# A change to a kernel

A Trainium2 kernel in raw Bass. Each change is traced through the code before it is run; then its result is given, and at the end why.

## The inputs

From the reference program:

~~~python
D_MODEL = 1024
BATCH = 1
SEQ = 256
DEPTH = 1
CHUNK = 64
D_CONV = 512
CONV_WIDTH = 31
N_HEADS = 8
HEAD_DIM = 64
D_ATTN = N_HEADS * HEAD_DIM
D_MIX = D_CONV + D_ATTN
Q_BLOCK = 128
D_FF = 2816
EPS = 1e-6
N_IN = 2 * D_CONV + 3 * D_ATTN + N_HEADS
DEPTH_2 = 2
PLE_DIM = 256
N_A_LAYERS = DEPTH_2 // 2
N_B_LAYERS = DEPTH_2 - N_A_LAYERS
GDN_HEADS = 8
GDN_HEAD_DIM = 128
GDN_WIDTH = GDN_HEADS * GDN_HEAD_DIM
CONV_WIDTH_2 = 4
GDN_CHUNK = 64
SB_HEADS = 8
SB_HEAD_DIM = 128
SB_WIDTH = SB_HEADS * SB_HEAD_DIM
SB_BLOCK = 128
FFN_HIDDEN = -(-8 * D_MODEL // (3 * 256)) * 256
_drawn_inputs = setup_inputs
def setup_inputs(seed=0):
    out = dict(first_inputs(seed))
    for name, value in second_inputs(seed + 1).items():
        if name != "x":
            out[name + "_2"] = value
    return out
def setup_inputs(seed=0):
    import zlib
    import numpy as np
    out = dict(_drawn_inputs(seed))
    spreads = {}
    factors = {'conv_ln_b': 4.036,
     'ffn2_norm': 3.006,
     'ln_mix_2': 3.091,
     'ln_ffn_2': 3.456,
     'ln_ple_2': 8.0,
     'gdn_norm_2': 5.851,
     'kv_norm_2': 5.529,
     'k_norm_2': 8.0,
     'sb_q_norm_2': 8.0}
    for name, (base, spread) in spreads.items():
        noise = np.random.default_rng([zlib.crc32(name.encode()), seed]).standard_normal(out[name].shape)
        drawn = base * np.exp(spread * noise) if base else spread * noise
        out[name] = __import__('jax').numpy.asarray(drawn.astype(out[name].dtype))
    for name, factor in factors.items():
        out[name] = (out[name] * factor).astype(out[name].dtype)
    return out
~~~

## The kernel

This version passes the check below. Parts that the changes do not touch are left out, as marked.

~~~python
from contextlib import ExitStack
import math
import concourse.bass as bass
from concourse import mybir
F32 = mybir.dt.float32
F32R = mybir.dt.float32r
ALU = mybir.AluOpType
ACT = mybir.ActivationFunctionType
AX_X = mybir.AxisListType.X
P = 128
EPS = 1e-6
BIG = 1e30
def build_program(nc, a, out):
    SEQ, D = a["x"].shape[1:]
    NT = SEQ // P
# ... lines 16 to 20 left out
    TAPS = a["conv_w"].shape[1]
# ... lines 22 to 25 left out
    HG = H2 // 4
# ... lines 27 to 32 left out
    PE_TAPS = 6
# ... lines 34 to 88 left out
    with ExitStack() as ctx:
# ... lines 90 to 92 left out
        def sem(name):
            if name not in made:
                made[name] = ctx.enter_context(nc.semaphore(name))
            return made[name]
# ... lines 97 to 107 left out
        bank = [ctx.enter_context(nc.psum_tensor(f"bank{i}", [P, 512], F32)) for i in range(8)]
# ... lines 109 to 113 left out
        with ExitStack() as lent:
            core_hi, core_lo = (lent.enter_context(nc.sbuf_tensor(n, [P, KD * SEQ], F32)) for n in ("core_hi", "core_lo"))
        xThi = sb("xThi", [P, KD, SEQ], F32R)
        xTlo = sb("xTlo", [P, KD, SEQ], F32R)
# ... lines 118 to 130 left out
        attn_gain = sb("attn_gain", [P, DC])
        forget_b = sb("forget_b", [P, H1])
        narrow = sb("narrow", [P, KD, 24])
        narrow_m = sb("narrow_m", [P, KD, 2, H1], F32R)
        narrow_g = sb("narrow_g", [P, KD, 2, 2 * H2], F32R)
        fold_m = sb("fold_m", [2 * H1, H1])
        fold_g = sb("fold_g", [4 * H2, 2 * H2])
        a_log = sb("a_log", [P, H2])
        dt_bias = sb("dt_bias", [P, H2])
        head_gain = sb("head_gain", [P, 3, P])
        GDNG, KG, QG = range(3)
        def region(always, *turns):
            got = []
            with ExitStack() as phase:
                got += [phase.enter_context(nc.sbuf_tensor(n, s, d)) for n, s, d in always]
                for specs in turns:
                    with ExitStack() as turn:
                        got += [turn.enter_context(nc.sbuf_tensor(n, s, d)) for n, s, d in specs]
            return got
        hThi, hTlo, hnat, silu, p_in, pThi, pTlo, pp, gate_s, row_chan, row_tap, row_tap4 = region(
            [("hThi", [P, KF, SEQ], F32R), ("hTlo", [P, KF, SEQ], F32R),
             ("hnat", [P, 2, NT, 256], F32), ("silu", [P, 2, NT, 256], F32)],
            [("p_in", [P, NT, PLE], F32), ("pThi", [P, 2, SEQ], F32R), ("pTlo", [P, 2, SEQ], F32R),
             ("pp", [P, NT, D], F32), ("gate_s", [P, NT, D], F32)],
            [("row_chan", [CT, P], F32), ("row_tap", [TAPS, DC], F32), ("row_tap4", [W4, QKV * P], F32)])
        (u, gs, y, a_nat, ln_row, qz, kz, v1, mask1, mask_r, ident_r, diag, zf, zfe, lf, cumx, p2, pT1, nmx, rsum, rinv, yA,
         yst, yms, yrs, y_nat, flT, c_sums, c_nmean, c_ssq, c_var, c_rstd) = region([
            ("u", [P, CT, PAD + SEQ], F32), ("gs", [P, CT, SEQ], F32), ("y", [P, CT, SEQ], F32),
            ("a_nat", [P, NT, DC], F32), ("ln_row", [P, 3, DC], F32),
            ("qz", [P, H1, SEQ], F32), ("kz", [P, H1, SEQ], F32), ("v1", [P, NT, DC], F32),
            ("mask1", [P, P], F32), ("mask_r", [P, P], F32R), ("ident_r", [P, P], F32R), ("diag", [P, CT * PE_TAPS, P], F32),
            ("zf", [P, NT, H1], F32), ("zfe", [P, NT, H1], F32),
            ("lf", [P, NT, H1], F32), ("cumx", [P, NT, H1 // 2, D1 + 1], F32),
            ("p2", [P, 2, 384], F32), ("pT1", [P, 2, 384], F32), ("nmx", [P, H1, NT], F32),
            ("rsum", [P, NT, H1], F32), ("rinv", [P, NT, H1], F32), ("yA", [P, NT, DC], F32),
            ("yst", [P, NT], F32), ("yms", [P, NT], F32), ("yrs", [P, NT], F32),
            ("y_nat", [P, NT, DC], F32), ("flT", [2 * H1, SEQ], F32), ("c_sums", [P, NT], F32), ("c_nmean", [P, NT], F32),
            ("c_ssq", [P, 2, NT], F32), ("c_var", [P, 2, NT], F32), ("c_rstd", [P, 2, NT], F32)])
# ... lines 169 to 175 stand in the diff
             ("dg", [P, 4, P], F32), ("dec", [P, 4, P], F32), ("AT", [P, HG, 4, P], F32),
# ... lines 177 to 183 stand in the diff
            ("vs", [P, NT, D], F32), ("kn", [P, NT, D], F32), ("xThi2", [P, KD, SEQ], F32R), ("xTlo2", [P, KD, SEQ], F32R),
            ("skT", [P, H2, SEQ], F32), ("sqT", [P, H2, SEQ], F32), ("sab", [P, H2, 384], F32), ("sq_s", [P, D], F32),
            ("smask", [P, 384], F32), ("sbig", [P, P], F32),
            ("neg_tri", [P, P], F32), ("neg_one", [P, P], F32), ("kss", [P, 2, NT, H2], F32), ("kms", [P, 2, NT, H2], F32),
            ("krs", [P, 2, NT, H2], F32)])
        def units(flat, n):
            return [flat[:, i * 512:(i + 1) * 512].rearrange("p (h c) -> p h c", h=4) for i in range(n)]
        flat = {name: x.rearrange("p a b -> p (a b)") for name, x in
                (("xs", xs[:]), ("u4", u4[:]), ("y4", y4[:]))}
        v0, c0, c1, x0, qk1 = (units(v_or_TU, HG), units(core_hi, 2 * HG), units(core_lo, HG), units(flat["xs"], 2 * HG),
                               units(flat["y4"], HG))
        A_, QK = [AT[:, g] for g in range(HG)] + x0[:HG], [QKT[:, g] for g in range(HG)] + qk1
        U, T = x0[HG:] + c0[:HG], [dg[:]] + c0[HG:] + c1[:1]
        Y = [flat["u4"][:, i * 256:(i + 1) * 256] for i in range(2 * HG)]
        UNITS = NT * HG
        vn = sq4[:, 0:2, :].rearrange("p a t -> p (a t)").rearrange("p (h c) -> p h c", h=4)
        vne = sq4[:, 2:4, :].rearrange("p a t -> p (a t)").rearrange("p (h c) -> p h c", h=4)
        DEC = (dec, vne)
        VN, VNE, R2, TQ = (vn, v0[0]), (vne, v0[1]), (dg, dec), units(flat["u4"], HG)
        o2 = xs
        G_, GL, ROWA, ROWQ, COL, CKS, CQS, CVN, BETA, TMP = range(10)
        raw_in = [sem(f"raw_in{i}") for i in range(RAW)]
        w_hi, w_half, w_lo, w_used = sem("w_hi"), sem("w_half"), sem("w_lo"), sem("w_used")
        def out_bank(t, h):
            return bank[(6, 7, 2, 3)[2 * t + h]]
        arrived, total = [], [0] * RAW
        for w, pieces in enumerate(slots):
            if w >= 2:
                total[w % RAW] += 16 * len(pieces)
            arrived.append(total[w % RAW])
        def ahead(follows):
            return {"up1": 3, "up2": 3, "up3": 3, "ple_g0": 4, "kv": 4, "ple_g1": 4}.get(follows, 2)
        FIRST, PIECES = 2, 4
        def split_done(w, piece=PIECES - 1):
            return PIECES * w + piece + 1 if w < FIRST else w + 1 + FIRST * (PIECES - 1)
        HALVED = sorted(first[x] + i for x in ("mix", "up1", "gdn", "up2", "ple_g0", "kv", "up3", "ple_g1")
                        for i in range(1, ahead(x)))
# ... lines 221 to 239 left out
        def _(sp):
# ... lines 241 to 289 left out
            for t in range(NT):
                for b in range(2):
                    c = slice(b * 512, (b + 1) * 512)
# ... lines 293 to 305 left out
        def _(act):
# ... lines 307 to 312 left out
            def split(n):
                while split_to[0] < min(n, NSLOT):
# ... lines 315 to 318 left out
                    act.activation(whi[w % SPLIT][:], raw[w % RAW][:], ACT.Copy).then_inc(w_hi, 1)
                    split_to[0] += 1
            def norm_sum(n, t, ready, value):
# ... lines 322 to 336 left out
                for b in range(2):
                    c = slice(b * 512, (b + 1) * 512)
                    if b:
                        act.wait_ge(ready, value)
                    ins = act.activation(junk[:, c], X[:, t, c], ACT.Square, scale=1.0 / ROOT_D, accum_out=sumsq[:, 2 * n + t, b:b + 1])
                ins.then_inc(sem("norm_ss"), 1)
            def turn_hi(name, t, dst=None, halves=range(2)):
                dst = dst or xThi
                for b in halves:
                    act.wait_ge(sem("turn_T"), 4 * turn(name) + 2 * t + b + 1)
                    act.activation(dst[:, 4 * b:4 * b + 4, t * P:(t + 1) * P],
                                   bank[4 + b][:].rearrange("p (k c) -> p k c", k=4),
                                   ACT.Copy).then_inc(sem("turn_hi"), 1)
# ... lines 350 to 364 left out
            def ffn(f):
                def hidden_hi(j):
                    act.wait_ge(sem("ffn_T"), NBLK * f + j + 1)
                    act.activation(hThi[:, 2 * j:2 * j + 2, :], bank[4 + j % 2][:].rearrange("p (k c) -> p k c", k=2),
                                   ACT.Copy).then_inc(sem("ffn_hi"), 1)
                for j in range(NBLK):
                    s = up_slot(f, j)
                    beside = f >= 2 and j == BESIDE
                    if f >= 2 and j == BESIDE - 2:
                        act.wait_ge(sem("p_T"), f - 1)
                        act.activation(pThi[:].rearrange("p k t -> p (k t)"), bank[6][:], ACT.Copy).then_inc(sem("p_hi"), 1)
                    if beside:
                        e = first[f"ple_p{f - 2}"]
                        split(e + SPLIT)
                        for t in range(NT):
                            act.wait_ge(*((sem("pp_mm0"), f - 1) if t == 0 else (w_used, e + 1)))
                            for h in range(2):
                                ins = act.activation(pp[:, t, h * 512:(h + 1) * 512], bank[6 + h][:], ACT.Copy)
# ... lines 383 to 399 left out
                    if f == 0 and j == 4:
                        act.wait_ge(sem("consts_in"), 16 * N_LOADS)
                        act.activation(narrow_m[:, :, 0, :], narrow[:, :, 0:H1], ACT.Copy)
                        act.activation(narrow_g[:, :, 0, :], narrow[:, :, H1:], ACT.Copy).then_inc(did("narrow_hi"), 1)
                split(first[f"down{f}"] + SPLIT)
                hidden_hi(NBLK - 1)
            def mixer1():
# ... lines 407 to 409 left out
                for t in range(NT):
                    ins = act.activation(a_nat[:, t, :], bank[t][:], ACT.Copy)
                ins.then_inc(did("m_a"), 1)
                act.wait_ge(*once("m_flx"))
                act.activation(flT[:], bank[6][0:2 * H1, 0:SEQ], ACT.Copy).then_inc(did("m_flT"), 1)
                def diagonals(taps):
                    for k in taps:
                        for c in range(CT):
                            ins = act.activation(diag[:, CT * k + c, :], ident[:], ACT.Copy,
                                                 scale=tap[:, c, TAPS - PE_TAPS + k:TAPS - PE_TAPS + k + 1])
# ... lines 420 to 434 left out
                for i in range(2):
                    for r in range(2):
                        rows = slice(r * D1, (r + 1) * D1)
                        ins = act.activation(qz[rows, 4 * i + r:4 * i + r + 3:2, :],
                                             bank[4 + i][rows, :].rearrange("p (c t) -> p c t", c=2), ACT.Copy, scale=D1 ** -0.5)
# ... lines 440 to 442 left out
                act.activation(cumx[:, :, :, 0], z6[:, :, :, 1], ACT.Copy)
                act.activation(cumx[:, :, :, D1], z6[:, :, :, 0], ACT.Copy).then_inc(did("m_cum_in"), 1)
                split(s + 7 + SPLIT)
                act.activation(ident_r[:], ident[:], ACT.Copy)
                act.activation(mask_r[:], mask1[:], ACT.Copy)
                diagonals(range(PE_TAPS // 2, PE_TAPS)).then_inc(did("m_diag1"), 1)
                split(s + 8 + SPLIT)
                for i in range(2):
                    for r in range(2):
                        rows = slice(r * D1, (r + 1) * D1)
                        ins = act.activation(kz[rows, 4 * i + r:4 * i + r + 3:2, :],
                                             bank[i][rows, :].rearrange("p (c t) -> p c t", c=2), ACT.Copy)
                ins.then_inc(did("m_k"), 1)
                act.wait_ge(*once("m_cumT"))
                for i in range(2):
                    for r in range(2):
                        row = slice((1 - r) * D1, (1 - r) * D1 + 1)
                        ins = act.activation(kz[row, 4 * i + r:4 * i + r + 3:2, :],
                                             bank[4 + i][row, :].rearrange("p (c t) -> p c t", c=2), ACT.Copy)
# ... lines 462 to 465 left out
                for t in range(NT):
                    ins = act.activation(v1[:, t, :], bank[2 + t][:], ACT.Copy)
                ins.then_inc(did("m_v"), 1)
                for h in range(H1 + 2):
                    if h == 3:
                        split(s + 10 + SPLIT)
                    if h < H1:
# ... lines 473 to 475 left out
                        for t in range(NT):
                            c = slice(0, P) if t == 0 else slice(P, 384)
# ... lines 478 to 480 left out
                    if h >= 2:
# ... lines 482 to 485 left out
                        act.activation(pT1[:, g % 2, :], bank[4 + g % 2][:, 0:384], ACT.Copy).then_inc(sem("at_pT"), 1)
                act.preload_act_table(ACT.Silu)
                def attention_hi(t):
                    act.wait_ge(sem("a_T"), t + 1)
                    act.activation(xThi[:, CT:KD, t * P:(t + 1) * P], bank[4 + t][:].rearrange("p (k c) -> p k c", k=4),
                                   ACT.Copy).then_inc(sem("a_hi"), 1)
# ... lines 492 to 494 left out
                for t in range(NT):
                    act.wait_ge(sem("c_T"), t + 1)
                    act.activation(y_nat[:, t, :], bank[t][:], ACT.Copy, accum_out=c_sums[:, t:t + 1]).then_inc(sem("c_sum"), 1)
# ... lines 498 to 512 left out
                for t in range(NT):
                    act.wait_ge(sem("c_outT"), t + 1)
                    act.activation(xThi[:, 0:CT, t * P:(t + 1) * P], bank[t][:].rearrange("p (k c) -> p k c", k=4),
                                   ACT.Copy).then_inc(sem("c_hi"), 1)
                split(last_group("mix_out") + SPLIT)
            def mixer2():
# ... lines 519 to 525 left out
                act.activation(abT, bank[7][0:4 * H2, 0:SEQ], ACT.Copy).then_inc(did("g_abT"), 1)
# ... lines 527 to 542 left out
                for b in range(6):
                    split(s + 2 * b + 1 + SPLIT)
                    if b == 5:
                        act.wait_ge(sem("g_ss"), 4)
                        step(act.activation(lkq[:].rearrange("p t h -> p (t h)"), bank[6][:, 0:4 * H2], ACT.Ln, bias=eps_col[:, 0:1]))
                        act.activation(lkq[:], lkq[:], ACT.Copy, scale=-0.5).then_inc(did("g_lkq"), 1)
# ... lines 549 to 551 left out
                        for g in range(HG):
                            act.wait_ge(sem("g_kn"), g + 1)
                            act.activation(knat[:, 4 * g:4 * g + 4, :].rearrange("p h c -> p (h c)"), bank[4 + g][:], ACT.Copy)\
# ... lines 555 to 558 left out
                    for i in range(2):
                        ins = act.activation(u4[:, 2 * i:2 * i + 2, PAD4:], bank[2 * (b % 2) + i][:].rearrange("p (c t) -> p c t", c=2),
                                             ACT.Copy)
                    ins.then_inc(sem("g_u"), 1)
                    if b == 1:
                        act.wait_ge(*once("g_cum"))
                        act.activation(vec[:, G_:GL + 1, :, :].rearrange("p v t h -> p (v t h)"), bank[7][:, 320:320 + 4 * H2], ACT.Copy)\
                        .then_inc(did("g_cum_in"), 1)
                        act.wait_ge(*once("g_masks"))
                        act.activation(gident_r[:], ident[:], ACT.Copy)
                        act.activation(gmask_r[:], maskT[:], ACT.Copy).then_inc(did("g_mask_r"), 1)
                    if b == 5:
                        decay(0)
                    split(s + 2 * b + 2 + SPLIT)
                    if b == 5:
                        for n in range(1, UNITS):
                            decay(n)
                    act.wait_ge(sem("g_conv"), 4 * W4 * (b + 1))
                    dst = qkT[:, 4 * b:4 * b + 4, :] if b < 4 else vT[:, 4 * (b - 4):4 * (b - 4) + 4, :]
                    ins = act.activation(dst, y4[:], ACT.Silu)
                    if b < 4:
                        step(ins)
                        if b:
                            act.wait_ge(sem("g_ss"), b)
                        act.activation(sq4[:], dst, ACT.Square).then_inc(sem("g_sq"), 1)
                    else:
                        ins.then_inc(sem("g_v"), 1)
                act.wait_ge(w_used, s + 14)
                for t in range(NT):
                    ins = act.activation(sg[:, t, 512:], bank[t][:], ACT.Copy)
                ins.then_inc(sem("g_gate"), 1)
                for n in range(UNITS, 2 * UNITS):
                    decay(n)
                split(s + 14 + SPLIT)
                act.wait_ge(sem("g_gate"), 2)
                act.activation(sg[:, :, 512:], sg[:, :, 512:], ACT.Silu).then_inc(sem("g_silu"), 1)
                act.wait_ge(*once("g_vexp"))
                for q in range(UNITS):
                    t, g = q // HG, q % HG
                    act.wait_ge(sem("g_vn"), q + 1)
                    for h in range(4):
                        ins = act.activation(bv[:, t, (4 * g + h) * P:(4 * g + h + 1) * P], bank[4 + q][:, h * P:(h + 1) * P], ACT.Copy,
                                             scale=vec[:, BETA, t, 4 * g + h:4 * g + h + 1])
# ... lines 602 to 608 stand in the diff
                    if g == HG - 1:
                        ins.then_inc(sem("g_oss"), 1)
                for g in range(HG):
                    act.wait_ge(sem("r_vn"), g + 1)
                    act.activation(VN[g][:].rearrange("p h c -> p (h c)"), bank[g][:], ACT.Copy).then_inc(sem("r_vn_in"), 1)
                for g in range(HG):
                    act.wait_ge(sem("r_S"), g + 1)
                    act.activation(S[:, 4 * g:4 * g + 4, :].rearrange("p h c -> p (h c)"), bank[4 + g][:], ACT.Copy)\
                        .then_inc(sem("r_S_in"), 1)
                for g in range(HG):
                    act.wait_ge(sem("r_o"), g + 1)
                    head_squares(0, g, lambda h: bank[2 + g][:, (h % 4) * P:(h % 4 + 1) * P])
                for g in range(HG):
                    act.wait_ge(sem("r_vn"), HG + g + 1)
                    act.activation(VN[g][:].rearrange("p h c -> p (h c)"), bank[6 + g][:], ACT.Copy).then_inc(sem("r_vn_in"), 1)
                turn_hi("gdn", 0)
                for g in range(HG):
                    act.wait_ge(sem("r_o1"), g + 1)
                    head_squares(1, g, lambda h: o2[:, 1, h * P:(h + 1) * P])
                turn_hi("gdn", 1)
                split(last_group("gdn_out") + SPLIT)
            def embed(i, m_before, n):
                norm(n, m_before, f"ple_g{i}")
                m = WIDE.index(f"ple_g{i}")
                split(last_group(f"ple_g{i}") + SPLIT)
                def gate(t):
                    for h in range(2):
                        wait_wide(act, m, t, h)
                        act.activation(gate_s[:, t, h * 512:(h + 1) * 512], out_bank(t, h)[:], ACT.Sigmoid).then_inc(sem("gate_s"), 1)
                return gate
            def mixer3(gate):
                s = first["kv"]
                def evacuate(b, dst):
                    for t in range(NT):
                        ins = act.activation(dst[:, t, (b % 2) * 512:(b % 2 + 1) * 512], bank[2 * (b % 2 if b < 4 else 0) + t][:],
                                             ACT.Copy)
                    ins.then_inc(sem("s_kqv"), 1)
# ... lines 646 to 652 left out
                def turned_heads(i, b, dst):
                    for t in range(NT):
                        act.wait_ge(sem("s_kT"), 4 * i + 2 * b + t + 1)
                        act.activation(dst[:, 4 * b:4 * b + 4, t * P:(t + 1) * P],
                                       bank[4 + t][:].rearrange("p (k c) -> p k c", k=4), ACT.Copy).then_inc(sem("s_kT_in"), 1)
                def exp_abs(heads):
# ... lines 659 to 661 left out
                    for h in heads:
                        act.wait_ge(sem("sb_abs"), h + 1)
                        act.activation(sab[:, h, :], sab[:, h, :], ACT.Exp, scale=-1.0).then_inc(sem("sb_exp"), 1)
# ... lines 665 to 711 left out
                for pair in range(H2 // 2):
# ... lines 713 to 715 left out
                    act.activation(xs[:, :, pair * 256:(pair + 1) * 256].rearrange("p t (h c) -> p h t c", h=2),
                                   z_bank(2 * pair)[:].rearrange("p (h t c) -> p h t c", h=2, t=2), ACT.Copy)\
# ... lines 718 to 721 left out
            def piece_hi(w, k):
                c = slice(k * 512, (k + 1) * 512)
                act.wait_ge(piece_in(w, k), 16)
                act.activation(whi[w][:, c], raw[w][:, c], ACT.Copy).then_inc(w_hi, 1)
            def first_hi(t, b):
                act.wait_ge(sem("turn_T"), 2 * t + b + 1)
                act.activation(xThi[:, 4 * b:4 * b + 4, t * P:(t + 1) * P], bank[4 + b][:].rearrange("p (k c) -> p k c", k=4),
                               ACT.Copy).then_inc(sem("turn_hi"), 1)
# ... lines 730 to 764 left out
        def _(pool):
# ... lines 766 to 770 left out
            def select(ap, cmp, fill, base, pattern, by_partition):
                return pool.affine_select(out=ap, in_=ap, compare_op=cmp, fill=fill, base=base, pattern=pattern,
                                          channel_multiplier=by_partition)
# ... lines 774 to 778 left out
            select(ident[:], ALU.not_equal, 1.0, 0, [[-1, P]], 1)
            select(upto[:], ALU.is_ge, 0.0, 0, [[1, P]], -1).then_inc(did("consts"), 1)
            pool.memset(fold_m[:], 0.0)
            step(pool.memset(fold_g[:], 0.0))
            for i in range(2):
                select(fold_m[:], ALU.not_equal, 1.0, -i * H1, [[-1, H1]], 1)
                ins = select(fold_g[:], ALU.not_equal, 1.0, -2 * i * H2, [[-1, 2 * H2]], 1)
# ... lines 786 to 790 left out
                step(pool.tensor_scalar(mean, sums, 1.0 / width, EPS, ALU.mult, ALU.add))
                pool.tensor_tensor(dst, mean, half[:, 0:sums.shape[-1]], ALU.pow).then_inc(sem(names[1]), 1)
            def norm(n, tiles=range(NT)):
                for t in tiles:
                    c = slice(2 * n + t, 2 * n + t + 1)
                    if n == 0:
                        root(rstd[:, c], meansq[:, c], sumsq[:, c, 0], D, ("norm_ss", "norm_rstd"), nth(n, t))
                        continue
                    pool.wait_ge(sem("norm_ss"), nth(n, t))
                    step(pool.tensor_scalar(meansq[:, c], sumsq[:, 2 * n + t, 0:1], sumsq[:, 2 * n + t, 1:2], EPS, ALU.add, ALU.add))
                    pool.tensor_tensor(rstd[:, c], meansq[:, c], half[:, 0:1], ALU.pow).then_inc(sem("norm_rstd"), 1)
            def mixer1():
                norm(1)
                pool.wait_ge(w_used, first["mix"])
                pool.memset(u[:, :, 0:PAD], 0.0).then_inc(did("m_zero_u"), 1)
                step(pool.memset(mask1[:], 0.0))
                select(mask1[:], ALU.is_ge, -BIG, 0, [[-1, P]], 1)
                pool.memset(kz[:], 0.0)
                pool.memset(cumx[:], 0.0)
                step(pool.memset(qz[:], 0.0))
                pool.memset(qz[0:1, 1:H1:2, :], -1.0)
                pool.memset(qz[D1:D1 + 1, 0:H1:2, :], -1.0).then_inc(did("m_minus"), 1)
                for t in range(NT):
                    root(yrs[:, t:t + 1], yms[:, t:t + 1], yst[:, t:t + 1], DC, ("a_ss", "a_rs"), t + 1)
                for i, name in enumerate(("c_ss", "c_rms")):
                    for t in range(NT):
                        root(c_rstd[:, i, t:t + 1], c_var[:, i, t:t + 1], c_ssq[:, i, t:t + 1], DC, (name, "c_rs"), t + 1)
            def mixer2():
                for t in range(NT):
                    norm(FINAL, (t,))
                    pool.wait_ge(sem("norm_rstd"), nth(FINAL, t))
                    c = slice(2 * FINAL + t, 2 * FINAL + t + 1)
                    step(pool.tensor_scalar(final_sq[:, t:t + 1], rstd[:, c], rstd[:, c], 1.0 / D, ALU.mult, ALU.mult))
                    c = slice(2 * FINAL + 2 + t, 2 * FINAL + 2 + t + 1)
                    pool.wait_ge(sem("norm_ss"), nth(FINAL + 1, t))
                    step(pool.tensor_scalar(meansq[:, c], sumsq[:, c, 0], final_sq[:, t:t + 1], EPS, ALU.mult, ALU.add))
                    pool.tensor_tensor(rstd[:, c], meansq[:, c], half[:, 0:1], ALU.pow).then_inc(sem("norm_rstd"), 1)
# ... lines 828 to 833 stand in the diff
                step(pool.memset(v, -1.0))
# ... lines 835 to 840 stand in the diff
                    ins = select(v, ALU.is_ge, 0.0, -b, [[-2 * b, 64 // b], [0, b]], 1)
                step(ins)
                for i, v in enumerate(views):
                    b = 2 ** (i + 1)
                    ins = select(v, ALU.is_ge, 0.0, 2 * b - 1, [[2 * b, 64 // b], [0, b]], -1)
                ins.then_inc(did("g_masks"), 1)
                pool.wait_ge(*once("g_zero"))
                for t in range(NT):
                    root(ors[:, t, :], oms[:, t, :], oss[:, t, :], P, ("g_oss", "g_ors"), t + 1)
            def mixer3():
                norm(7)
                pool.wait_ge(w_used, first["kv"])
                pool.memset(smask[:], 1.0)
                pool.memset(sbig[:], 0.0)
                pool.memset(neg_one[:], -1.0)
                step(pool.memset(neg_tri[:], -1.0))
                for c in (0, 2 * P):
                    select(smask[:, c:c + P], ALU.is_ge, 0.0, -1, [[1, P]], -1)
                select(sbig[:], ALU.is_ge, -BIG, -1, [[1, P]], -1)
                select(neg_tri[:], ALU.is_ge, 0.0, 0, [[-1, P]], 1).then_inc(did("s_masks"), 1)
                for i in range(2):
                    for b in range(2):
                        for t in range(NT):
                            h = slice(4 * b, 4 * b + 4)
                            root(krs[:, i, t, h], kms[:, i, t, h], kss[:, i, t, h], P, ("s_kss", "s_krs"), 4 * i + 2 * b + t + 1)
            norm(0)
            mixer1()
            norm(2)
            mixer2()
            norm(5)
            norm(6)
            mixer3()
            norm(9)
            norm(10)
        @block.vector
        def _(dve):
            split_to = [FIRST]
# ... lines 878 to 882 left out
            def split(n):
                while split_to[0] < min(n, NSLOT):
                    w = split_to[0]
                    dve.wait_ge(w_hi, split_done(w))
                    if w in HALVED:
                        c = slice(0, SLOT // 2)
                        dve.tensor_tensor(wlo[w % SPLIT][:, c], raw[w % RAW][:, c], whi[w % SPLIT][:, c].bitcast(F32),
                                          ALU.subtract).then_inc(w_half, 1)
                    c = slice(SLOT // 2 if w in HALVED else 0, SLOT)
# ... lines 892 to 894 left out
            def norm_scale(n, t):
# ... lines 896 to 903 left out
                for b in range(2):
                    part = slice(b * 512, (b + 1) * 512)
                    dve.scalar_tensor_tensor(out=xs[:, t, part], in0=X[:, t, part], scalar=rstd[:, c:c + 1], in1=gain[n % 2][:, part],
                                             op0=ALU.mult, op1=ALU.mult).then_inc(sem("turn_in"), 1)
            def turn_lo(name, t, hi=None, lo=None):
                hi, lo = hi or xThi, lo or xTlo
                for b in range(2):
                    dve.wait_ge(sem("turn_hi"), 4 * turn(name) + 2 * t + b + 1)
                    part = (slice(None), slice(4 * b, 4 * b + 4), slice(t * P, (t + 1) * P))
# ... lines 913 to 926 left out
            def residual(name, scale):
                m = WIDE.index(name)
                def add(t):
                    for h in range(2):
                        wait_wide(dve, m, t, h)
                        dve.scalar_tensor_tensor(
                            out=X[:, t, h * 512:(h + 1) * 512], in0=out_bank(t, h)[:], scalar=scale,
# ... lines 934 to 975 left out
            def mixer1():
                s = first["mix"]
                taps = [0]
                def convolve(n):
                    for k in range(taps[0], min(taps[0] + n, TAPS - PE_TAPS)):
                        for c in range(CT):
                            src = u[:, c, k:k + SEQ]
# ... lines 983 to 1002 left out
                step(dve.tensor_tensor(zf[:], bank[6][:, SEQ:SEQ + NT * H1].rearrange("p (t h) -> p t h", t=NT),
# ... lines 1004 to 1061 left out
            def mixer2():
                s = first["gdn"]
                def log_decay():
                    dve.wait_ge(*once("g_ab"))
                    z7 = bank[7][:, SEQ:SEQ + 4 * H2].rearrange("p (t h) -> p t h", t=NT)
# ... lines 1067 to 1083 left out
                def decayed(n):
# ... lines 1085 to 1088 left out
                    dve.tensor_tensor((A_ + QK)[n], bank[6 + n % 2][:].rearrange("p (h c) -> p h c", h=4), DEC[n % 2][:], ALU.mult)\
                       .then_inc(sem("g_AQ"), 1)
                def paired(q):
                    dve.wait_ge(sem("g_AQ"), q + 1)
                    dve.tensor_tensor(U[q], A_[q], pair[:].unsqueeze(1).broadcast_to([P, 4, P]), ALU.mult).then_inc(sem("i_pair"), 1)
                def unit_diagonal(q):
                    dve.wait_ge(sem("i_pair"), q + 1)
                    dve.tensor_tensor(U[q], U[q], ident[:].unsqueeze(1).broadcast_to([P, 4, P]), ALU.add).then_inc(sem("i_one"), 1)
                def first_T(q):
                    dve.wait_ge(sem("i_one"), q + 1)
                    dve.transpose(T[q].rearrange("p h c -> p (h c)"), U[q].rearrange("p h c -> p (h c)")).then_inc(sem("i_T0"), 1)
# ... lines 1100 to 1106 left out
                for b in range(6):
# ... lines 1108 to 1122 left out
                    for k in range(W4):
                        for c in range(4):
                            w, src = tap4[:, 4 * b + c, k:k + 1], u4[:, c, k:k + SEQ]
# ... lines 1126 to 1154 left out
                for l in range(1, 6):
                    b, n = 2 ** l, UNITS * (l - 1)
                    for q in range(UNITS):
                        dve.wait_ge(sem("i_Y"), n + q + 1)
                        dve.tensor_tensor(Y[q].rearrange("p (h i j) -> p h i j", h=4, j=b),
# ... lines 1160 to 1164 left out
                    for q in range(UNITS + 1):
                        if q < UNITS:
                            v = T[q].rearrange("p h (i j) -> p (h i) j", j=2 * b)[:, :, 0:b]
# ... lines 1168 to 1170 left out
                        if q:
                            dve.wait_ge(sem("i_T"), n + q)
                            if l < 5:
                                ins = dve.transpose(U[q - 1].rearrange("p h c -> p (h c)"), T[q - 1].rearrange("p h c -> p (h c)"))
                            else:
                                for r in (0, 64):
                                    ins = dve.transpose(U[q - 1][r:r + 32, :, r + 32:r + 64], T[q - 1][r + 32:r + 64, :, r:r + 32])
                            ins.then_inc(sem("i_U"), 1)
                split(s + 14 + SPLIT)
                for q in range(UNITS):
                    dve.wait_ge(sem("i_Z"), UNITS * 5 + q + 1)
                    dve.tensor_tensor(U[q][0:64, :, 64:], U[q][0:64, :, 64:], bank[q][0:64, 0:256].rearrange("p (h c) -> p h c", h=4),
# ... lines 1183 to 1197 left out
                def gated(t, head):
                    dve.wait_ge(sem("g_ors"), t + 1)
                    for h in range(H2):
                        c = slice(h * P, (h + 1) * P)
# ... lines 1202 to 1219 left out
            def embed(i, n):
# ... lines 1221 to 1223 left out
                def add_gated(t):
                    dve.wait_ge(sem("pp_in"), 2 * i + t + 1)
                    for b in range(2):
                        c = slice(b * 512, (b + 1) * 512)
# ... lines 1228 to 1287 left out
            def piece_lo(w, k):
                c = slice(k * 512, (k + 1) * 512)
                dve.wait_ge(w_hi, split_done(w, k))
                dve.tensor_tensor(wlo[w][:, c], raw[w][:, c], whi[w][:, c].bitcast(F32), ALU.subtract).then_inc(w_lo, 1)
            def first_scale(t, b):
                c = slice(b * 512, (b + 1) * 512)
# ... lines 1294 to 1297 left out
            def first_lo(t, b):
                part = (slice(None), slice(4 * b, 4 * b + 4), slice(t * P, (t + 1) * P))
# ... lines 1300 to 1350 left out
        def _(pe):
# ... lines 1352 to 1430 left out
            def block_cols(s, src, banks, k_ready=None, halfway=None):
                tiles = [slice(0, SEQ)] if k_ready is None else [slice(t * P, (t + 1) * P) for t in range(NT)]
                for t, tok in enumerate(tiles):
                    for h in range(2):
# ... lines 1435 to 1440 left out
                        for k in range(4):
                            for c in range(4):
                                at = k * 512 + c * P
                                off = (c % 2) * SEQ
# ... lines 1445 to 1450 left out
            def narrow_cols(psum, weights, n):
                for k in range(KD):
                    both = weights[:, k].rearrange("p i n -> p (i n)")
                    pe.matmul(psum[0:2 * n, 0:SEQ], both, xThi[:, k, :], start=k == 0, stop=False, skip_group_check=True)
                    ins = pe.matmul(psum[0:n, 0:SEQ], weights[:, k, 0, :], xTlo[:, k, :], start=False, stop=k == KD - 1,
# ... lines 1456 to 1467 left out
            def ffn(f):
                def hidden_T(j):
# ... lines 1470 to 1472 left out
                    for k in range(2):
                        for t in range(NT):
                            ins = pe.transpose(bank[4 + j % 2][:, k * SEQ + t * P:k * SEQ + (t + 1) * P],
# ... lines 1476 to 1540 left out
            def mixer1():
# ... lines 1542 to 1549 left out
                for c in range(CT):
                    for t in range(NT):
                        off = (c % 2) * SEQ + t * P
# ... lines 1553 to 1556 left out
                folded(bank[6], SEQ, flT, fold_m, H1).then_inc(did("m_fl"), 1)
# ... lines 1558 to 1565 left out
                for j in range(H1 // 2):
                    for t in range(NT):
                        off = (j % 2) * SEQ + t * P
# ... lines 1569 to 1572 left out
                def scores(h):
# ... lines 1574 to 1576 left out
                    for t in range(NT):
                        c = slice(0, P) if t == 0 else slice(P, 384)
                        d = slice(0, P) if t == 0 else slice(2 * P, 384)
# ... lines 1580 to 1596 left out
                for i in range(2, H1 + 3):
# ... lines 1598 to 1609 left out
                    if i >= 3:
# ... lines 1611 to 1614 left out
                        o = slice(h * D1, (h + 1) * D1)
# ... lines 1616 to 1645 left out
            def mixer2():
                s = first["gdn"]
                def squares(b):
                    pe.wait_ge(sem("g_sq"), b + 1)
                    for c in range(4):
                        for t in range(NT):
                            col = t * 2 * H2 + 4 * b + c
                            ins = pe.matmul(bank[6][:, col:col + 1], sq4[:, c, t * P:(t + 1) * P], ones[:, 0:1], start=True, stop=True)
                    ins.then_inc(sem("g_ss"), 1)
                def gate_logits():
                    pe.wait_ge(*once("g_abT"))
                    folded(bank[7], SEQ, abT, fold_g, 2 * H2).then_inc(did("g_ab"), 1)
# ... lines 1658 to 1677 left out
                                ins = pe.transpose(bank[4 + g][:, h * P:(h + 1) * P], qkT[:, H2 + 4 * g + h, 0:P], ident[:])
                            ins.then_inc(sem("g_kn"), 1)
                def decay(n):
                    q, i = n % UNITS, n // UNITS
                    t, g = q // HG, q % HG
                    tok = slice(t * P, (t + 1) * P)
                    row, kq = bank[4 + n % 2], bank[6 + n % 2]
                    if n >= 2:
                        pe.wait_ge(sem("g_dec"), n - 1)
                    pe.matmul(row[:].rearrange("p (h c) -> p h c", h=4), gident_r[:], gmask_r[:].unsqueeze(1).broadcast_to([P, 4, P]),
                              start=True, stop=False, skip_group_check=True)
                    for h in range(4):
                        ins = pe.matmul(row[:, h * P:(h + 1) * P], vec[:, ROWA + i, t, 4 * g + h:4 * g + h + 1].broadcast_to([P, P]),
                                        ident[:], start=False, stop=True, skip_group_check=True)
                    ins.then_inc(sem("g_row"), 1)
                    if n >= 2:
                        pe.wait_ge(sem("g_AQ"), n - 1)
                    off = 0 if i else H2
                    for h in range(4):
                        ins = pe.matmul(kq[:, h * P:(h + 1) * P], qkT[:, H2 + 4 * g + h, tok], qkT[:, off + 4 * g + h, tok],
                                        start=True, stop=True)
                    ins.then_inc(sem("g_kq"), 1)
                def values(q):
                    t, g = q // HG, q % HG
                    pe.wait_ge(sem("g_AQ"), 2 * UNITS)
                    for h in range(4):
                        ins = pe.transpose(bank[4 + q][:, h * P:(h + 1) * P], vT[:, 4 * g + h, t * P:(t + 1) * P], ident[:])
                    ins.then_inc(sem("g_vn"), 1)
                pe.wait_ge(sem("g_knat"), HG)
                pe.wait_ge(*once("g_vec"))
                pe.wait_ge(*once("g_mask_r"))
                pe.wait_ge(sem("g_u"), 5)
                block_rows(s + 12, xT, [bank[0], bank[1]], beside=lambda h, t: decay(NT * h + t))
                for n in range(UNITS, 2 * UNITS):
                    decay(n)
                pe.wait_ge(sem("g_u"), 6)
                pe.wait_ge(sem("g_gate"), 2)
# ... lines 1715 to 1726 stand in the diff
                            values(HG * (l - 2) + q)
                    for q in range(UNITS):
                        pe.wait_ge(*((sem("i_one"), q + 1) if l == 1 else (sem("i_U"), n + q + 1 - UNITS)))
                        pe.wait_ge(*((sem("i_Y_in"), n + q + 1) if l < 6 else (sem("i_Y6"), q + 1)))
                        for h in range(4):
                            c = slice(h * 64, (h + 1) * 64)
# ... lines 1733 to 1739 stand in the diff
                    for h in range(4):
                        ins = pe.matmul(psum[:, h * P:(h + 1) * P], lhs(h), rhs(h), start=True, stop=True)
                    return ins
                for g in range(HG):
                    pe.wait_ge(sem("i_T"), UNITS * 5 + g + 1)
                    pe.wait_ge(sem("g_bv"), g + 1)
                    heads(bank[g], lambda h: U[g][:, h, :], lambda h: bv[:, 0, (4 * g + h) * P:(4 * g + h + 1) * P])\
                        .then_inc(sem("r_vn"), 1)
                def first_out(g):
                    pe.wait_ge(sem("i_T"), UNITS * 5 + 2 + g + 1)
                    pe.wait_ge(sem("r_vn_in"), g + 1)
                    heads(bank[2 + g], lambda h: QK[g][:, h, :], lambda h: VN[g][:, h, :]).then_inc(sem("r_o"), 1)
                first_out(0)
                for g in range(HG):
                    pe.wait_ge(sem("r_vne"), g + 1)
                    heads(bank[4 + g], lambda h: knat[:, 4 * g + h, :], lambda h: VNE[g][:, h, :]).then_inc(sem("r_S"), 1)
                for g in range(1, HG):
                    first_out(g)
                pe.wait_ge(sem("i_T"), UNITS * 6)
                for g in range(HG):
                    pe.wait_ge(sem("r_S_in"), g + 1)
                    heads(bank[6 + g], lambda h: qkT[:, H2 + 4 * g + h, last], lambda h: S[:, 4 * g + h, :]).then_inc(sem("r_kS"), 1)
                for g in range(HG):
                    heads(bank[g], lambda h: qkT[:, 4 * g + h, last], lambda h: S[:, 4 * g + h, :]).then_inc(sem("r_qS"), 1)
                for g in range(HG):
                    pe.wait_ge(sem("r_r"), g + 1)
                    heads(bank[6 + g], lambda h: U[HG + g][:, h, :], lambda h: R2[g][:, h, :]).then_inc(sem("r_vn"), 1)
                turn_T("gdn", 0)
                for g in range(HG):
                    pe.wait_ge(sem("r_vn_in"), HG + g + 1)
                    heads(bank[2 + g], lambda h: QK[HG + g][:, h, :], lambda h: VN[g][:, h, :]).then_inc(sem("r_o"), 1)
            def one_tile_first(name, beside=3):
                def ready(i, t):
                    if i % 2 == 0:
                        turned(name, t, i // 2)
                    if (i, t) == (beside, 0):
                        turn_T(name, 1)
                return ready
            def p_turn(i):
                pe.wait_ge(sem("p_in"), 32 * (i + 1))
                for k in range(2):
                    for t in range(NT):
                        ins = pe.transpose(bank[6][:, k * SEQ + t * P:k * SEQ + (t + 1) * P], p_in[:, t, k * P:(k + 1) * P], ident[:])
# ... lines 1783 to 1792 left out
            def mixer3():
# ... lines 1794 to 1805 left out
                def scores(heads):
                    for h in heads:
                        z = z_bank(h)
                        pe.matmul(z[:, 0:SEQ], skT[:, h, 0:P], sqT[:, h, :], start=True, stop=False, skip_group_check=True)
                        pe.matmul(z[:, SEQ:384], skT[:, h, P:], sqT[:, h, P:], start=False, stop=False, skip_group_check=True)\
                          .then_inc(sem("sb_z"), 1)
                def suffix(h):
                    z, sp_ = z_bank(h), sab[:, h, :]
                    pe.wait_ge(sem("sb_sp"), h + 1)
                    pe.matmul(z[:, 0:SEQ], neg_tri[:], sp_[:, 0:SEQ], start=False, stop=False, skip_group_check=True)
                    pe.matmul(z[:, P:SEQ], neg_one[:], sp_[:, SEQ:], start=False, stop=True, skip_group_check=True)
                    pe.matmul(z[:, SEQ:384], neg_tri[:], sp_[:, SEQ:], start=False, stop=False, skip_group_check=True)
                    pe.matmul(z[:, 0:P], ident[:], sbig[:], start=False, stop=True, skip_group_check=True)
                    pe.matmul(z[:, SEQ:384], ident[:], sbig[:], start=False, stop=True, skip_group_check=True)\
                      .then_inc(sem("sb_sfx"), 1)
                def output(h):
                    pe.wait_ge(sem("sb_w"), h + 1 + (h % 2 == 0))
                    o, c = z_bank(h - h % 2), (h % 2) * SEQ
                    v = [vs[:, t, h * P:(h + 1) * P] for t in range(NT)]
                    pe.matmul(o[:, c:c + P], sab[:, h, 0:P], v[0], start=True, stop=True)
                    pe.matmul(o[:, c + P:c + SEQ], sab[:, h, P:SEQ], v[0], start=True, stop=False)
                    pe.matmul(o[:, c + P:c + SEQ], sab[:, h, SEQ:], v[1], start=False, stop=True).then_inc(sem("sb_pv"), 1)
# ... lines 1828 to 1892 left out
            def first_block():
                for t in range(NT):
                    for h in range(2):
                        pe.wait_ge(sem("turn_lo"), 2 * t + h + 1)
                        for k in range(4):
# ... lines 1898 to 1902 left out
                            at = slice(k * 512, (k + 1) * 512)
# ... lines 1904 to 1946 left out
~~~

## The check

Each version is built for the chip and then run in the instruction-level simulator with its race detector on. The run must end, and the outputs must be finite and agree with the reference within bounds. A version can fail by a data race, a semaphore race, a deadlock, NaN or inf, wrong values, a read of memory that it has not written, or a refusal by the build. The simulator fills memory that was never written with NaN and refuses most reads of bytes that still belong to an earlier tile.

## Change 1, to the kernel above

~~~diff
--- before.py
+++ after.py
@@ -169,7 +169,7 @@
         LNG, LNB, ONG = range(3)
         aff = xs[:, :, DC:]
         (qkT, sg, zab, eab, gl, lkq, vec, knat, bv, dg, dec, AT, QKT, pair, lvl, maskT, gident_r, gmask_r, S, oss, oms, ors, v_or_TU, u4, y4,
-         sq4) = region(
+         sq4, lower) = region(
             [("qkT", [P, 2 * H2, SEQ], F32), ("sg", [P, NT, D], F32), ("zab", [P, NT, 2 * H2], F32),
              ("eab", [P, NT, 2 * H2], F32), ("gl", [P, NT, 2 * H2], F32), ("lkq", [P, NT, 2 * H2], F32),
              ("vec", [P, 10, NT, H2], F32), ("knat", [P, H2, P], F32), ("bv", [P, NT, D], F32),
@@ -177,7 +177,7 @@
              ("QKT", [P, HG, 4, P], F32), ("pair", [P, P], F32), ("lvl", [P, 5, 64], F32), ("maskT", [P, P], F32), ("gident_r", [P, P], F32R), ("gmask_r", [P, P], F32R), ("S", [P, H2, P], F32),
              ("oss", [P, NT, H2], F32), ("oms", [P, NT, H2], F32), ("ors", [P, NT, H2], F32),
              ("v_or_TU", [P, H2 * SEQ], F32), ("u4", [P, 4, PAD4 + SEQ], F32), ("y4", [P, 4, SEQ], F32),
-             ("sq4", [P, 4, SEQ], F32)])
+             ("sq4", [P, 4, SEQ], F32), ("lower", [P, 1], F32)])
         abT = dg[0:4 * H2, 0:2, :].rearrange("p a b -> p (a b)")
         vT = v_or_TU[:].rearrange("p (h t) -> p h t", h=H2)
         (vs, kn, xThi2, xTlo2, skT, sqT, sab, sq_s, smask, sbig, neg_tri, neg_one, kss, kms, krs) = region([
@@ -602,7 +602,8 @@
                     ins.then_inc(sem("g_bv"), 1)
                 for q in range(UNITS):
                     act.wait_ge(sem("i_Y"), UNITS * 5 + q + 1)
-                    act.activation(Y[q][64:], bank[q][64:, 0:256], ACT.Copy).then_inc(sem("i_Y6"), 1)
+                    act.activation(Y[q].rearrange("p (h c) -> p h c", h=4), bank[q][:].rearrange("p (h c) -> p h c", h=4)[:, :, 0:64],
+                                   ACT.Copy, scale=lower[:]).then_inc(sem("i_Y6"), 1)
                 def head_squares(t, g, head):
                     for h in range(4 * g, 4 * g + 4):
                         ins = act.activation(bv[:, 0, h * P:(h + 1) * P], head(h), ACT.Square, accum_out=oss[:, t, h:h + 1])
@@ -828,6 +829,7 @@
                 pool.wait_ge(w_used, first["gdn"])
                 pool.memset(u4[:, :, 0:PAD4], 0.0).then_inc(did("g_zero"), 1)
                 pool.memset(maskT[:], 0.0)
+                pool.memset(lower[:], 1.0)
                 pool.memset(pair[:], 0.0)
                 step(pool.memset(lvl[:], 1.0))
                 v = pair[:].rearrange("p (i j) -> p i j", j=2)[:, :, 1:2]
@@ -835,6 +837,7 @@
                 step(select(v, ALU.is_ge, 0.0, 0, [[-2, 64], [0, 1]], 1))
                 select(v, ALU.is_ge, 0.0, 0, [[2, 64], [0, 1]], -1)
                 select(maskT[:], ALU.is_ge, -BIG, 0, [[1, P]], -1)
+                select(lower[:], ALU.is_ge, 0.0, -64, [[0, 1]], 1)
                 views = [lvl[:, l - 1, :].rearrange("p (i j) -> p i j", j=2 ** l) for l in range(1, 6)]
                 for i, v in enumerate(views):
                     b = 2 ** (i + 1)
@@ -1715,12 +1718,10 @@
                 pe.wait_ge(sem("g_v"), 2)
                 for l in range(1, 7):
                     b, n = 2 ** l, UNITS * (l - 1)
-                    k = slice(0, P if l < 6 else 64)
                     for q in range(UNITS):
                         pe.wait_ge(*((sem("i_T0"), q + 1) if l == 1 else (sem("i_T"), n + q + 1 - UNITS)))
                         for h in range(4):
-                            c = slice(0, P if l < 6 else 64)
-                            ins = pe.matmul(bank[q][:, h * c.stop:(h + 1) * c.stop], A_[q][k, h, :], T[q][k, h, c], start=True, stop=True)
+                            ins = pe.matmul(bank[q][:, h * P:(h + 1) * P], A_[q][:, h, :], T[q][:, h, :], start=True, stop=True)
                         ins.then_inc(sem("i_Y"), 1)
                     if l in (2, 3):
                         for q in range(HG):
@@ -1733,7 +1734,7 @@
                             if l < 6:
                                 ins = pe.matmul(bank[q][:, c], U[q][:, h, :], Y[q][:, c], start=True, stop=True)
                             else:
-                                ins = pe.matmul(bank[q][0:64, c], Y[q][64:, c], U[q][64:, h, 64:], start=True, stop=True)
+                                ins = pe.matmul(bank[q][0:64, c], Y[q][:, c], U[q][:, h, 64:], start=True, stop=True)
                         ins.then_inc(sem("i_Z"), 1)
                 last = slice(P, 2 * P)
                 def heads(psum, lhs, rhs):
~~~

### Trace

1. The diff, hunk by hunk.
- Hunks 1 and 2: the mixer2 region gains `lower`, [P, 1] F32, 4 bytes a partition.
- Hunk 3 (ACT): the level-6 copy writes all 128 partitions of `Y[q]` as [P, 4, 64], reads columns 0:64 of each 128-wide head of `bank[q]`, takes `scale=lower[:]`, and still increments `i_Y6`.
- Hunk 4 (Pool): `pool.memset(lower[:], 1.0)`.
- Hunk 5 (Pool): `select(lower[:], ALU.is_ge, 0.0, -64, [[0, 1]], 1)`.
- Hunk 6 (PE): the first matmul at l = 6 takes full `A_[q][:, h, :]` and `T[q][:, h, :]` and writes `bank[q][:, h*128:(h+1)*128]`.
- Hunk 7 (PE): the second matmul at l = 6 contracts over 128 partitions, `Y[q][:, c]` against `U[q][:, h, 64:]`.

2. Constants. NT = 2, H2 = 8, HG = 2, UNITS = 4. At l = 6, n = 20. The matmuls raise `i_Y` to 21..24, and ACT waits for `UNITS * 5 + q + 1` = 21..24. PE waits for `i_Y6` at q + 1 = 1..4. No count changes and no wait is removed.

3. Space. `lower` is the last entry of its region and very small. The total cannot be formed from the printed lines.

4. Pool writes of `lower`. Is the select ordered after the memset? The memset is followed by `pool.memset(pair[:], 0.0)` and `step(pool.memset(lvl[:], 1.0))`, then two more `step` calls, before the select. The body of `step` is left out. Its printed use is to wrap the last producer before a reader or an overwriting write on the same engine. The Trainium skill, GPSIMD Engine Reference, says a Pool instruction completes only when all eight cores are done, and warns that consecutive instructions are no barrier between cores. Each core handles its own 16 partitions in both instructions, so no cross-core read arises, and three steps lie in between.

5. Value of `lower`. With base -64, channel multiplier 1 and pattern step 0, the tested expression is p - 64. For p = 0 it is -64 and the fill 0.0 is written. For p = 63 it is -1, also 0.0. For p = 64 it is 0 and 1.0 is kept, up to p = 127. `maskT` uses the same convention: j - p >= 0 keeps 0, otherwise -BIG. So `lower` is 1 on partitions 64..127.

6. Earlier owners of the region's bytes. The regions overlay one another, so the mixer2 region lies on bytes of the ffn and mixer1 regions. The memset stands behind `pool.wait_ge(w_used, first["gdn"])`. PE raises `w_used` to that value only after the slots of ffn 2's down projection, and those matmuls were the last readers of `hThi` and `hTlo`. The mixer1 buffers were finished earlier along the same chain. Pool's mixer3 writes stand behind `pool.wait_ge(w_used, first["kv"])`, which PE reaches after its waits on `i_Y6`. For Pool's writes the overlay is ordered on both sides.

7. ACT's read of `lower`. Is it ordered after the select? The select is followed by `step(ins)` and then by `ins.then_inc(did("g_masks"), 1)` on the last level select. ACT executes `act.wait_ge(*once("g_masks"))` at b == 1 of its `range(6)` loop, which is earlier in its stream than the new activation. That wait closes the question. A [128, 1] fp32 SBUF pointer as `scale` is a form that the Trainium skill, ScalarE: Activation LUTs, allows. The printed `scale=vec[:, BETA, t, ...]` on a Copy out of PSUM has the same operand kinds.

8. First matmul at l = 6. The output is 128 columns per head and 512 in total, one bank, with `start=True, stop=True` on each. It is the same instruction as at l = 1..5. Is the old content of `bank[q]` drained? PE waits for `i_T` >= 20 + q + 1 - 4 = 17..20. That count is raised by the DVE update of `T[q]` at l = 5, which reads the bank; its lines are partly left out. The old code already wrote all 128 partitions of the bank, columns 0:256, behind this wait, and levels 2..5 rewrite 512 columns behind the same form of wait. `T[q]` rows 64..127 are read additionally. They are covered by the same `i_T` count, and afterwards DVE's transpose only reads `T`.

9. Value of the product. Old: out[m, j] = sum over k < 64 of A[k, m] T[k, j], for j < 64. New: the sum runs over k < 128. The extra terms are A[k >= 64, m] T[k >= 64, j < 64]. `T` starts as `dve.transpose(T[q], U[q])` of `A_ * pair + ident`. `pair` keeps column 2i + 1 only where p - 2i >= 0 and 2i - p >= 0, so that matrix is 2x2 block diagonal. The Trainium skill, VectorE: DVE Perf Modes, says this transpose works on 32x32 blocks, so off-diagonal blocks stay zero. Level l adds entries inside blocks of size 2b, at most 64 at l = 5. Hence T[64:, 0:64] is zero, and the extra terms vanish for finite `A_`, which levels 1..5 already read whole. Lines 1160 to 1164 and 1168 to 1170 are left out.

10. The ACT copy. Head h reads columns 128h..128h+63: 0..63 for h = 0, 384..447 for h = 3. It writes `Y[q]` columns 64h..64h+63, which matches `c = slice(h * 64, (h + 1) * 64)`. `Y[q]` is 256 wide, q = 3 ends at column 1024, and `u4` has 4 × (PAD4 + 256) columns. All read bytes were written by the four matmuls. Rows 0..63 become a finite value times 0, which is 0.

11. New write to `Y[q][0:64]`. Who touched it last? DVE wrote it at l = 5 and raised `i_Y_in`. PE waited on that and read it in the second matmul of l = 5, then raised `i_Z`. DVE's update of `T` consumes that product and raises `i_T`. PE waits for 17 + q, issues the l = 6 matmul and raises `i_Y` to 21 + q, which ACT waits for. The chain covers the whole `Y[q]`, because the l = 5 matmul read all partitions.

12. Second matmul at l = 6. The stationary operand is [128, 64], the moving operand [128, 64], the output partitions 0..63. Both inputs start at partition 0, one row tile. The new read is `U[q][0:64, h, 64:]`. It was written whole by `paired`, `unit_diagonal` and the full transposes at l = 1..4, and is zero. At l = 5 DVE writes blocks [0:32, 32:64] and [64:96, 96:128]. PE waits for `i_U` >= 17 + q, raised on the last of those transposes. The upper rows contribute 0 × 0, so the sum equals the old one over rows 64..127.

13. DVE then writes `U[q][0:64, :, 64:]`, the bytes PE now reads. It first executes `dve.wait_ge(sem("i_Z"), UNITS * 5 + q + 1)`, = 21..24. That increment is attached to the h = 3 matmul, and matmuls complete in program order. The write follows the read. ACT's read of `bank[q]` ends before PE overwrites it, through `i_Y6`.

14. Bank neighbours. `values` uses banks 4..7 at l = 2 and 3, apart from banks 0..3. Later users of `u4` (`TQ`) and `bank[g]` follow `i_T` counts above 20, which come after `i_Z`.

15. Weighing. No certain fault was found. The riskiest new accesses are PE's read of `U[q][0:64, h, 64:]`, closed by the `i_Z` wait in step 13, and ACT's read of `lower`, closed by `act.wait_ge(*once("g_masks"))`. The remaining doubt is the space total and the left-out lines. The forecast is a pass.

Verdict before the run: it passes the check (chance of passing: 88 in 100).

### Result

The version passed the check. It also gave the right result on a Trainium2 chip.

## Why change 1 passed

A near version failed with a data race:

~~~text
RaceCondition: Serialization hazard (Pool instruction with Q7 core 4 writing SBUF partitions 64-79 then Pool instruction with Q7 core 0 writing SBUF partitions 64-79): the earlier instruction is Pool instruction #62 and engine Pool is only synchronized with Pool instructions through #59 when the current instruction issues; two Q7 cores both reading, or both writing, the same 16 SBUF partitions at the same time can corrupt data and hang the Pool engine (seen on trn2 hardware). Make the Pool engine wait for the earlier instruction's completion before it issues the current one.
Earlier instruction:
I-2475 :  PL Memset out=[dt.float32@maskT_set:[[128, 128], [1, 128]]] mode=Const constant=0 
[cut]
~~~

From that version to this one:

~~~diff
--- before.py
+++ after.py
@@ -830,6 +830,5 @@
                 pool.memset(u4[:, :, 0:PAD4], 0.0).then_inc(did("g_zero"), 1)
                 pool.memset(maskT[:], 0.0)
-                pool.memset(lower[0:64], 0.0)
-                pool.memset(lower[64:], 1.0)
+                pool.memset(lower[:], 1.0)
                 pool.memset(pair[:], 0.0)
                 step(pool.memset(lvl[:], 1.0))
@@ -839,4 +838,5 @@
                 select(v, ALU.is_ge, 0.0, 0, [[2, 64], [0, 1]], -1)
                 select(maskT[:], ALU.is_ge, -BIG, 0, [[1, P]], -1)
+                select(lower[:], ALU.is_ge, 0.0, -64, [[0, 1]], 1)
                 views = [lvl[:, l - 1, :].rearrange("p (i j) -> p i j", j=2 ** l) for l in range(1, 6)]
                 for i, v in enumerate(views):
~~~

The weakest place is the Pool code that fills `lower`. `pool.memset(lower[:], 1.0)` follows `pool.memset(maskT[:], 0.0)` with no wait. It holds because both cover all 128 partitions from partition 0, so each 16-partition group stays with one Q7 core. The zeros on partitions 0..63 come later from `select(lower[:], ALU.is_ge, 0.0, -64, [[0, 1]], 1)`, also full width, three `step` calls after the memset.

The near version issued `pool.memset(lower[0:64], 0.0)` and `pool.memset(lower[64:], 1.0)` there. The message names the `maskT` memset (I-2475, Pool #62, synchronized only through #59) with core 4 writing partitions 64-79, then core 0 writing them. The second instruction is cut. It must be the memset of `lower[64:]`: of the two removed lines only that one writes partitions 64-79, and the lines that both versions share passed.

The deciding rule comes from the message: two cores must not both write, or both read, one 16-partition group at once. The tensors here differ. No chip run of the near version is shown.

The passing kernel also has a memset from partition 64, `qz[D1:D1 + 1, 0:H1:2, :]`. There `step(pool.memset(qz[:], 0.0))` precedes it, and only the `qz[0:1, ...]` memset lies between.

The trace in hindsight. The "ffn 2" of step 6 holds only as the second ffn, f = 1 in the code: the tuple in `HALVED` names "up1", "gdn", "up2" in that order, so `ffn(2)` comes after `gdn`.

Step 4 decided it, with steps 7, 9, 12 and 13. It compared only the memset and select of `lower`, not the unwaited `maskT` memset before it. "Each core handles its own 16 partitions" holds here because both instructions start at partition 0; by the message it is not general. Step 15 did not rank this place as riskiest.

Step 6 closed the later side with mixer3 and skipped the ffn that follows `gdn`. Steps 4 (`step`), 6, 8, 9, 11 and 14 (`TQ`) rested on left-out lines. The build settles step 3's space doubt; the correct values, on the chip too, support the zero blocks of steps 9 and 12.

To carry over. When a change adds a Pool instruction, check its start partition against its unwaited Pool neighbours, on other tensors too: a write starting at partition 64 behind an unwaited full-width write was flagged as two Q7 cores on one 16-partition group, while a full-width memset plus select passed.
